# A change to a kernel

A Trainium2 kernel in Tile for eight cores. Each change is traced through the code before it is run; then its result is given, and at the end why.

## The inputs

From the reference program:

~~~python
D_MODEL = 2048
BATCH = 1
SEQ = 256
DEPTH = 1
CHUNK = 64
Q_BLOCK = 128
MEM_LEN = 256
EPS = 1e-6
CONV_WIDTH = 1024
SHORT_CONV_K = 3
DIFF_HEADS = 8
DIFF_QK_DIM = 64
DIFF_V_DIM = 2 * DIFF_QK_DIM
DIFF_QK_WIDTH = DIFF_HEADS * 2 * DIFF_QK_DIM
DIFF_WIDTH = DIFF_HEADS * DIFF_V_DIM
CROSS_HEADS = 4
CROSS_HEAD_DIM = 256
CROSS_WIDTH = CROSS_HEADS * CROSS_HEAD_DIM
N_BRANCH = 3
D_FF = 5632
FFN_CONV_K = 3
IN_SPLITS = (CONV_WIDTH, CONV_WIDTH, CONV_WIDTH, DIFF_QK_WIDTH, DIFF_QK_WIDTH, DIFF_WIDTH, CROSS_WIDTH)
IN_WIDTH = sum(IN_SPLITS)
IN_OFFSETS = tuple(int(o) for o in np.cumsum(IN_SPLITS)[:-1])
kernel_name = "hybrid_gated_conv_diffattn_memxattn_block"
_drawn_inputs = setup_float32
def setup_float32(seed: int = 0) -> dict:
    key = jax.random.key(0)
    ks = jax.random.split(key, 26)
    def nrm(k, shape, scale):
        return jax.random.normal(k, shape, jnp.float32) * scale
    def gain(k, shape):
        return 1.0 + 0.05 * jax.random.normal(k, shape, jnp.float32)
    L, D = DEPTH, D_MODEL
    return {
        "x": nrm(ks[0], (BATCH, SEQ, D), 1.0),
        "mem": nrm(ks[1], (BATCH, MEM_LEN, D), 1.0),
        "g_mix_pre": gain(ks[2], (L, D)),
        "w_in": nrm(ks[3], (L, D, IN_WIDTH), D ** -0.5),
        "w_gate": nrm(ks[4], (L, D, N_BRANCH * D), D ** -0.5),
        "b_gate": nrm(ks[5], (L, N_BRANCH * D), 0.02),
        "conv_w": nrm(ks[6], (L, SHORT_CONV_K, CONV_WIDTH), SHORT_CONV_K ** -0.5),
        "w_conv_out": nrm(ks[7], (L, CONV_WIDTH, D), CONV_WIDTH ** -0.5),
        "lambda_q1": nrm(ks[8], (L, DIFF_QK_DIM), 0.1),
        "lambda_k1": nrm(ks[9], (L, DIFF_QK_DIM), 0.1),
        "lambda_q2": nrm(ks[10], (L, DIFF_QK_DIM), 0.1),
        "lambda_k2": nrm(ks[11], (L, DIFF_QK_DIM), 0.1),
        "g_diff_sub": gain(ks[12], (L, DIFF_V_DIM)),
        "w_diff_out": nrm(ks[13], (L, DIFF_WIDTH, D), DIFF_WIDTH ** -0.5),
        "g_mem": gain(ks[14], (L, D)),
        "w_mem_kv": nrm(ks[15], (L, D, 2 * CROSS_WIDTH), D ** -0.5),
        "w_cross_out": nrm(ks[16], (L, CROSS_WIDTH, D), CROSS_WIDTH ** -0.5),
        "w_o": nrm(ks[17], (L, D, D), D ** -0.5),
        "g_mix_post": gain(ks[18], (L, D)),
        "g_ffn_pre": gain(ks[19], (L, D)),
        "w_up": nrm(ks[20], (L, D, 2 * D_FF), D ** -0.5),
        "ffn_conv_w": nrm(ks[21], (L, FFN_CONV_K, 2 * D_FF), FFN_CONV_K ** -0.5),
        "w_down": nrm(ks[22], (L, D_FF, D), D_FF ** -0.5),
        "g_ffn_post": gain(ks[23], (L, D)),
    }
def setup_float32(seed=0):
    import zlib
    import numpy as np
    out = dict(_drawn_inputs(seed))
    spreads = {}
    factors = {'b_gate': 8.0, 'lambda_k1': 8.0, 'lambda_q2': 8.0, 'g_mem': 8.0}
    for name, (base, spread) in spreads.items():
        noise = np.random.default_rng([zlib.crc32(name.encode()), seed]).standard_normal(out[name].shape)
        drawn = base * np.exp(spread * noise) if base else spread * noise
        out[name] = __import__('jax').numpy.asarray(drawn.astype(out[name].dtype))
    for name, factor in factors.items():
        out[name] = (out[name] * factor).astype(out[name].dtype)
    return out
def setup_inputs():
    return {k: jnp.asarray(v).astype(jnp.bfloat16) for k, v in setup_float32(0).items()}
~~~

## The kernel

This version passes the check below.

~~~python
from contextlib import ExitStack
from concourse import bass, mybir
from concourse.libnrt import PhysicalAddress, get_dma_mask_from_physical, logical_to_physical_core_id
from concourse.masks import make_identity
BF = mybir.dt.bfloat16
F32 = mybir.dt.float32
ACT = mybir.ActivationFunctionType
ALU = mybir.AluOpType
AX = mybir.AxisListType
GROUPS = [list(range(8))]
EPS = 1e-6
def input_shard_spec():
    ax = ("core_a", "core_b", "hbm")
    return {
        "x": (None, None, ax),
        "mem": (None, None, ax),
        "g_mem": (None, ax),
        "conv_w": (None, None, ax),
        "w_conv_out": (None, None, ax),
        "w_diff_out": (None, None, ax),
        "w_cross_out": (None, None, ax),
        "w_o": (None, None, ax),
        "w_down": (None, None, ax),
        "g_ffn_post": (None, ax),
        "g_mix_post": (None, ax),
    }
def kernel(tc, ins, outs):
    nc = tc.nc
    V, S, G, T, SY = nc.vector, nc.scalar, nc.gpsimd, nc.tensor, nc.sync
    es = ExitStack()
    es.enter_context(tc.manual_schedule(engines={mybir.EngineType.PE, mybir.EngineType.DVE, mybir.EngineType.Activation, mybir.EngineType.Pool}))
    P = es.enter_context(tc.tile_pool(name="persist", bufs=1))
    PS = es.enter_context(tc.tile_pool(name="ps", bufs=8, space=bass.MemoryType.PSUM))
    def psum(dtype=F32):
        n = 512 if dtype == F32 else 1024
        return PS.tile([128, n], dtype, tag="ps", name="ps")
    def tt(out, a, b, op, eng=None):
        return (eng or V).tensor_tensor(out=out, in0=a, in1=b, op=op)
    def ts(out, a, s1, s2, op0, op1=None):
        if op1 is None:
            return V.tensor_scalar(out=out, in0=a, scalar1=s1, scalar2=None, op0=op0)
        return V.tensor_scalar(out=out, in0=a, scalar1=s1, scalar2=s2, op0=op0, op1=op1)
    def stt(out, a, s, b, op0, op1):
        return V.scalar_tensor_tensor(out=out, in0=a, scalar=s, in1=b, op0=op0, op1=op1)
    def act(out, a, f, **kw):
        return S.activation(out=out, in_=a, func=f, **kw)
    pid = SY.partition_id()
    pair_col = pid * 128 + (pid % 2) * 896
    GX = P.tile([128, 40, 256], BF, name="GX")
    Gt = GX[:, 0:24, :].rearrange("p (b r) f -> p b r f", b=3)
    Mt = GX[:, 24:40, :].rearrange("p (r h) (j f) -> p r h j f", h=2, j=2)
    G01 = GX[:, 0:32, :].rearrange("p (g h r) (c f) -> p g h r c f", g=2, h=2, c=2)
    G2 = GX[:, 32:40, :].rearrange("p a b -> p (a b)").rearrange("p (h r f) -> p h r f", h=2, r=8)
    def ga(b, r, h):
        return G2[:, h, r, :] if b == 2 else G01[:, b // 3, h, r, b % 3, :]
    Zt = P.tile([128, 8, 2, 2, 128], BF, name="Zt")
    Sx = P.tile([128, 2, 256], F32, name="Sx")
    STG = P.tile([128, 2, 8, 1], F32, name="STG")
    STB = P.tile([128, 2, 8, 2], F32, name="STB")
    STX = P.tile([128, 2, 8, 2], F32, name="STX")
    msx = P.tile([128, 2], F32, name="msx")
    WO3 = P.tile([128, 24, 256], BF, name="wout")
    w_out = [WO3[:, i * 8:i * 8 + 8, :] for i in range(3)]
    X2 = WO3[:, 0:16, :].rearrange("p (r t) f -> p r t f", t=2)
    w_o = P.tile([128, 16, 256], BF, name="wo")
    Ft = w_o.rearrange("p (r t) f -> p r t f", t=2)
    SSx = P.tile([128, 2, 8, 2], F32, name="SSx")
    GH = P.tile([128, 4, 256], BF, name="GH")
    w_up = [P.tile([128, 8, 1408], BF, name="wup0"), None]
    xg2 = P.tile([128, 16, 256], BF, name="xg2")
    PT = P.tile([128, 128], F32, name="PT")
    PRa = P.tile([18, 128], BF, name="PRa")
    PRm = P.tile([16, 128], BF, name="PRm")
    PRb = P.tile([64, 128], BF, name="PRb")
    idb = P.tile([128, 128], BF, name="idb")
    idf = P.tile([128, 128], F32, name="idf")
    onesf = P.tile([128, 128], F32, name="onesf")
    onesb = P.tile([128, 128], BF, name="onesb")
    rbc = P.tile([128, 256], F32, name="rbc")
    rA = P.tile([128, 2, 128], BF, name="rA")
    r2 = P.tile([128, 2, 128], F32, name="r2")
    rT = P.tile([128, 2], F32, name="rT")
    half = P.tile([128, 8], F32, name="halfc")
    xoT = P.tile([128, 2, 256], BF, name="xoT")
    gpost = P.tile([128, 256], BF, name="gpost")
    gates = P.tile([128, 6, 256], BF, name="gates")
    mT = P.tile([128, 2, 2, 128], BF, name="mT")
    zb = P.tile([128, 2, 2, 128], BF, name="zb")
    qz = P.tile([128, 2, 256], BF, name="qz")
    kT = P.tile([128, 256], BF, name="kT")
    XV = P.tile([128, 256], BF, name="XV")
    xq = P.tile([128, 256], BF, name="xq")
    kc = P.tile([128, 256], BF, name="kc")
    XM = P.tile([128, 256], BF, name="XM")
    ccn = P.tile([128, 256], BF, name="ccn")
    cvn = P.tile([128, 256], BF, name="cvn")
    GW = P.tile([128, 48, 256], BF, name="GW")
    w_g = [GW[:, i * 16:i * 16 + 16, :] for i in range(3)]
    w_dn = GW[:, 0:40, :].rearrange("p (b c) n -> p b c n", b=5)
    w_dh = GW[:, 40:44, :]
    xg = P.tile([128, 16, 256], BF, name="xg")
    h2 = xg.rearrange("p a f -> p (a f)").rearrange("p (h k f) -> p h k f", h=2, k=16)
    ot = xg.rearrange("p a f -> p (a f)").rearrange("p (t d) -> p t d", t=2)
    ecm = tc.tile_pool(name="early", bufs=1)
    E = ecm.__enter__()
    xo = E.tile([128, 2, 256], BF, name="xo")
    memo = E.tile([128, 2, 256], BF, name="memo")
    lam4 = E.tile([1, 4, 64], BF, name="lam4")
    w_pr = [E.tile([128, 16, 256], BF, name=f"wpr{i}") for i in range(3)]
    w_cb = E.tile([128, 16, 128], BF, name="wcb")
    R = [E.tile([128, 2, 256], BF, name=f"rp{i}") for i in range(4)]
    w_pr.append(E.tile([128, 16, 256], BF, name="wpr3"))
    moT = E.tile([128, 2, 256], BF, name="moT")
    memT = GX[:, 24:40, :]
    inflight = []
    params = []
    win = [6.0]
    SYNC = mybir.DependencyInfo(mybir.DependencyClass.Sync, mybir.DependencyReason.DATA)
    def wload(out, in_, cost):
        ins_ = SY.dma_start(out=out, in_=in_)
        tot = cost
        for prev, c in reversed(inflight):
            if tot + c > win[0]:
                tc.add_manual_dep(ins_.ins, prev, SYNC, reason="bounded prefetch")
                break
            tot += c
        inflight.append((ins_.ins.name, cost))
        if params:
            params.pop(0)()
    def load_row(eng, dst, n):
        eng.dma_start(out=dst, in_=ins[n][0].rearrange("(a b) -> a b", b=128))
    def load_pair(i, part=range(4)):
        src_, off = ((ins["w_in"], 3072), (ins["w_in"], 5120), (ins["w_mem_kv"], 0), (ins["w_in"], 1024))[i]
        src = src_[0].rearrange("(k p) c -> p k c", p=128)[:, :, bass.ds(pair_col + off, 256)]
        for q in part:
            ks = slice(q * 4, q * 4 + 4) if i else slice(q % 2 * 8 + q // 2, q % 2 * 8 + 8, 2)
            wload(w_pr[i][:, ks], src[:, ks], 0.79)
    def load_cb():
        src = ins["w_in"][0].rearrange("(k p) c -> p k c", p=128)[:, :, bass.ds(pid * 128, 128)]
        for q in range(4):
            wload(w_cb[:, q * 4:q * 4 + 4], src[:, q * 4:q * 4 + 4], 0.73)
    def load_gate(i):
        src = ins["w_gate"][0].rearrange("(k p) c -> p k c", p=128)[:, :, bass.ds(pid * 256 + i * 2048, 256)]
        for q in range(4):
            wload(w_g[i][:, q * 4:q * 4 + 4], src[:, q * 4:q * 4 + 4], 0.79)
    R_MIX, R_MEM, R_FFN, R_BG, R_CW, R_SUB, R_GO, R_FG, R_FV, R_FH, R_GF = 0, 16, 32, 64, 70, 73, 74, 76, 91, 106, 109
    S.dma_start(out=xo[:], in_=ins["x"][0].rearrange("(t p) d -> p t d", p=128))
    load_row(S, PRa[0:16], "g_mix_pre")
    S.dma_start(out=PRa[16:18], in_=ins["g_mem"][0].rearrange("(a b) -> a b", b=128))
    make_identity(nc, idb[:])
    V.memset(PRb[:], 0.0)
    V.memset(onesf[:], 1.0)
    make_identity(nc, idf[:])
    G.memset(half[:], -0.5)
    V.memset(onesb[:], 1.0)
    V.memset(qz[64:128, 0, :], 0.0)
    V.memset(qz[0:64, 1, :], 0.0)
    B0 = 64
    fcw = ins["ffn_conv_w"][0].rearrange("t (h c) -> t h c", h=2)
    def prow(r, n, src):
        SY.dma_start(out=PRb[r - B0:r - B0 + n, :], in_=src)
    def fold(src):
        return src.rearrange("(a b) -> a b", b=128)
    load_pair(0, (0, 1, 2))
    win[0] = 3.3
    c1cm = tc.collective(replica_groups=GROUPS, sems=80, shared_outs=[X2, Ft, SSx[:], GH[:], STX[:], xg2[:], GX[:], Zt[:], Sx[:], STG[:], STB[:], qz[:], kT[:], XV[:], xq[:], kc[:], XM[:], ccn[:], cvn[:]])
    c1 = c1cm.__enter__()
    sent = {}
    def send(cc, sem, pieces, to=range(8)):
        n_eng = 16 // len(to)
        for arm in tc.SwitchCoreId([mybir.EngineType.Pool], n=256):
            me = arm.logical % 8
            base = arm.logical - me
            phys = [logical_to_physical_core_id(base + r, arm.node_id_4 & 1, trn_type="TRN2") for r in range(8)]
            taken, tr = 0, []
            reach = {d: get_dma_mask_from_physical(phys[me], phys[d]) for d in (me ^ t for t in to)}
            for d in sorted(reach, key=lambda d: bin(reach[d]).count("1")):
                free = reach[d] & ~taken
                mask = sum(1 << e for e in [e for e in range(16) if free >> e & 1][:n_eng])
                taken |= mask
                pa = PhysicalAddress.from_phys(phys[d])
                mine = [(src, bass.Dst(dst, rid=pa.rid, pnc=pa.pnc, write_sem=cc.sems[sem].sem)) for src, dst in pieces(me, d)]
                if len(mine) == 1:
                    tr.append(bass.RemoteDMATransfer(dma_engine_mask=mask, srcs=[mine[0][0]], dsts=[mine[0][1]], alu_op=0))
                else:
                    tr.append(bass.RemoteDMATransfer(dma_engine_mask=mask, pieces=[([bass.Src(s_)], [d_]) for s_, d_ in mine], alu_op=0))
            local = cc.sems[len(cc.sems) // 2 + sem]
            cc.remote_dma_fused(tr, local_sem=local)
        sent[id(cc), sem] = [src for d in range(2) for src, _ in pieces(d, d ^ to[0])]
        return 16
    def finish(cc, sems):
        for sem in sems:
            cc.wait_inc(cc.sems[len(cc.sems) // 2 + sem], 16, acquire_for_writing=sent[id(cc), sem], block_collective=True)
    def allgather(cc, dst, src, sem, acq):
        inc = send(cc, sem, lambda me, d: [(src, dst(me))])
        cc.wait_inc(cc.sems[sem], inc, acquire=[acq])
    def col(r):
        return PT[:, r:r + 1]
    own = E.tile([128, 2, 2], F32, name="own")
    def own_stats(i, src, dve):
        for t in range(2):
            junk = E.tile([128, 256], BF, tag=f"junk{i}", name="junk")
            if dve:
                V.scalar_tensor_tensor(out=junk[:], in0=src[:, t], scalar=1.0, in1=src[:, t], op0=ALU.mult, op1=ALU.mult, accum_out=own[:, i, t:t + 1])
            else:
                act(junk[:], src[:, t], ACT.Square, accum_out=own[:, i, t:t + 1])
    def own_T(src):
        p = psum(BF)
        for j in range(2):
            for t in range(2):
                T.transpose(p[:, j * 256 + t * 128:j * 256 + t * 128 + 128], src[:, t, j * 128:(j + 1) * 128], idb[:])
        return p
    def norm_stat(rc, ms, i):
        sq = E.tile([128, 2], F32, tag="sq", bufs=2, name="sq")
        V.tensor_reduce(out=sq[:], in_=STX[:, i].rearrange("p r t -> p t r"), axis=AX.X, op=ALU.add)
        ts(ms, sq[:], 1.0 / 2048, EPS, ALU.mult, ALU.add)
        tt(rc, ms, half[:, 0:2], ALU.pow, eng=G)
    def bcast(dst, c, n):
        dg = E.tile([128, 2, 128], F32, tag="diag", name="diag")
        for t in range(2):
            ts(dg[:, t, :], idf[:], c[:, t:t + 1], None, ALU.mult)
        p = psum()
        for t in range(2):
            T.matmul(p[:, t * 128:(t + 1) * 128], lhsT=onesf[:], rhs=dg[:, t, :], start=True, stop=True)
        act(dst, p[:, 0:256], ACT.Copy)
    EO = [k for j in range(2) for k in range(j, 16, 2)]
    def proj(w, src, p, cols=slice(0, 128)):
        for k in range(16):
            T.matmul(p, lhsT=w[:, k, cols], rhs=src[:, k, :], start=(k == 0), stop=(k == 15))
    def spin(n):
        w = psum()
        for _ in range(n):
            T.matmul(w[:, 0:128], lhsT=idb[:], rhs=idb[:], start=True, stop=True)
    S.preload_act_table(ACT.Exp)
    spin(24)
    px = [psum(BF) for _ in range(2)]
    for j in range(2):
        for t in range(2):
            T.transpose(px[j][:, t * 128:t * 128 + 128], xo[:, t, j * 128:(j + 1) * 128], idb[:])
    own_stats(0, xo, False)
    V.tensor_copy(out=xoT[:, 0], in_=px[0][:, 0:256])
    inc = send(c1, 16, lambda me, d: [(xoT[:, 0], xg2[:, 2 * me])])
    c1.wait_inc(c1.sems[16], inc, acquire=[xg2[:, 0:16:2]])
    mark = V.tensor_copy(out=xoT[:, 1], in_=px[1][:, 0:256])
    inc = send(c1, 9, lambda me, d: [(xoT[:, 1, 0:128], xg2[:, 2 * me + 1, 0:128])])
    c1.wait_inc(c1.sems[9], inc, acquire=[xg2[:, 1:16:2, 0:128]])
    inc = send(c1, 39, lambda me, d: [(xoT[:, 1, 128:256], xg2[:, 2 * me + 1, 128:256]), (own[:, 0], STX[:, 0, me])])
    c1.wait_inc(c1.sems[39], inc, acquire=[xg2[:, 1:16:2, 128:256], STX[:, 0]])
    inflight.clear()
    inflight.append((mark.ins.name, 9.0))
    wload(memo[:], ins["mem"][0].rearrange("(t p) d -> p t d", p=128), 0.36)
    load_pair(0, (3,))
    load_row(SY, PRm[0:16], "g_ffn_pre")
    for i, n in enumerate(("lambda_q1", "lambda_k1", "lambda_q2", "lambda_k2")):
        G.dma_start(out=lam4[:, i, :], in_=ins[n][:, :])
    G.dma_start(out=PRb[R_SUB - B0:R_SUB - B0 + 1, :], in_=ins["g_diff_sub"][:, :])
    G.dma_start(out=PRb[R_CW - B0:R_CW - B0 + 3, :], in_=ins["conv_w"][0])
    G.dma_start(out=PRb[R_GO - B0:R_GO - B0 + 2, :], in_=fold(ins["g_mix_post"][0]))
    params += [lambda i=i: prow(R_BG + 2 * i, 2, fold(ins["b_gate"][0][bass.ds(pid * 256 + i * 2048, 256)])) for i in range(3)]
    params.append(lambda: prow(R_GF, 2, fold(ins["g_ffn_pre"][0][bass.ds(pid * 256, 256)])))
    for r, h in ((R_FG, 0), (R_FV, 1)):
        for t in range(3):
            params.append(lambda r=r, h=h, t=t: prow(r + 5 * t, 5, fold(fcw[t, h, bass.ds(pid * 704, 640)])))
    for h in range(2):
        params.append(lambda h=h: SY.dma_start(out=PRb[R_FH - B0:R_FH - B0 + 3, h * 64:h * 64 + 64], in_=fcw[:, h, bass.ds(pid * 704 + 640, 64)]))
    load_pair(1)
    load_pair(2)
    load_pair(3)
    load_cb()
    load_gate(1)
    load_gate(2)
    load_gate(0)
    for i, n in ((1, "w_diff_out"), (2, "w_cross_out"), (0, "w_conv_out")):
        src = ins[n][0].rearrange("(k p) c -> p k c", p=128)
        for q in range(2):
            wload(w_out[i][:, q * 4:q * 4 + 4], src[:, q * 4:q * 4 + 4], 0.79)
    wov = ins["w_o"][0].rearrange("(k p) c -> p k c", p=128)
    for q in range(4):
        wload(w_o[:, q * 4:q * 4 + 4], wov[:, q * 4:q * 4 + 4], 0.79)
    upv = ins["w_up"][0].rearrange("(k p) c -> p k c", p=128)
    def load_up_a():
        for k in range(0, 16, 2):
            for lo, off in ((0, 0), (768, 5632)):
                wload(w_up[k // 8][:, k % 8:k % 8 + 2, lo:lo + 384], upv[:, k:k + 2, bass.ds(pid * 704 + off, 384)], 0.59)
    def load_up_b():
        for k in range(0, 16, 2):
            for lo, n, off, c in ((384, 320, 384, 0.5), (1152, 256, 5632 + 384, 0.4)):
                wload(w_up[k // 8][:, k % 8:k % 8 + 2, lo:lo + n], upv[:, k:k + 2, bass.ds(pid * 704 + off, n)], c)
            if k % 4 == 2:
                wload(w_up[k // 8][:, k % 8 - 2:k % 8 + 2, 704:768], upv[:, k - 2:k + 2, bass.ds(pid * 704 + 5632 + 640, 64)], 0.37)
    ptp = psum(BF)
    T.transpose(ptp[:, 0:18], PRa[:], idb[0:18, 0:18])
    V.tensor_copy(out=PT[:, 0:18], in_=ptp[:, 0:18])
    spin(40)
    def scale_x(j, tok):
        for i, k in enumerate(range(j, 16, 2)):
            if i % 3 < 2:
                ts(xg[:, k, tok], xg2[:, k, tok], col(R_MIX + k), None, ALU.mult)
            else:
                act(xg[:, k, tok], xg2[:, k, tok], ACT.Copy, scale=col(R_MIX + k))
    scale_x(0, slice(0, 256))
    pp = psum()
    def pair0(ks, tok, cs=range(2)):
        for c in cs:
            for k in ks:
                T.matmul(pp[:, c * 256 + tok.start:c * 256 + tok.stop], lhsT=w_pr[0][:, k, c * 128:c * 128 + 128], rhs=xg[:, k, tok],
                         start=(k == 0 and c == 0), stop=(k == 15), skip_group_check=True)
    pair0(EO[:8], slice(0, 256), (0,))
    px = own_T(memo)
    pair0(EO[:8], slice(0, 256), (1,))
    own_stats(1, memo, False)
    scale_x(1, slice(0, 128))
    pair0(EO[8:], slice(0, 128))
    for j in range(2):
        ts(moT[:, j], px[:, j * 256:(j + 1) * 256], col(R_MEM + j), None, ALU.mult)
    norm_stat(rT[:], msx[:], 0)
    inc = send(c1, 15, lambda me, d: [(moT.rearrange("p a b -> p (a b)"), memT[:, 2 * me:2 * me + 2].rearrange("p a b -> p (a b)")), (own[:, 1], STX[:, 1, me])])
    c1.wait_inc(c1.sems[15], inc, acquire=[memT, STX[:, 1]])
    scale_x(1, slice(128, 256))
    pair0(EO[8:], slice(128, 256))
    rM = E.tile([128, 2], F32, name="rM")
    msm = E.tile([128, 2], F32, name="msm")
    rmb = E.tile([128, 256], F32, name="rmb")
    lp = E.tile([1, 2, 64], F32, name="lp")
    ls = E.tile([1, 2], F32, name="ls")
    le = E.tile([1, 4], F32, name="le")
    nlam = E.tile([128, 1], F32, name="nlam")
    vv = E.tile([128, 2, 128], BF, name="vv")
    pd = E.tile([128, 2, 2, 256], BF, name="pd")
    G.memset(pd[:], 0.0)
    def pair_mm(i, src):
        ps2 = psum()
        for c in range(2):
            proj(w_pr[i], src, ps2[:, c * 256:(c + 1) * 256], slice(c * 128, c * 128 + 128))
        return ps2
    def pair_send(i, ps2, rb, dsts, acq):
        tt(R[i][:], ps2[:].rearrange("p (c f) -> p c f", c=2), rb[:].unsqueeze(1).broadcast_to([128, 2, 256]), ALU.mult)
        inc = send(c1, 10 + i, lambda me, d: dsts(me % 2, R[i][:, d % 2]), to=[0, 1])
        c1.wait_inc(c1.sems[10 + i], inc, acquire=acq)
    bcast(rbc[:], rT, "r")
    ptp = psum(BF)
    T.transpose(ptp[:, 0:16], PRm[:], idb[0:16, 0:16])
    pair_send(0, pp, rbc, lambda kind, r: [(r[0:64], qz[0:64, 0]), (r[64:128], qz[64:128, 1])] if kind == 0 else [(r, kT[:])], [qz[:], kT[:]])
    V.tensor_copy(out=PT[:, 32:48], in_=ptp[:, 0:16])
    for i in range(2):
        tt(lp[:, i, :], lam4[:, 2 * i, :], lam4[:, 2 * i + 1, :], ALU.mult)
    V.tensor_reduce(out=ls[:], in_=lp[:], axis=AX.X, op=ALU.add)
    act(le[:, 0:2], ls[:], ACT.Exp)
    tt(le[:, 2:3], le[:, 1:2], le[:, 0:1], ALU.subtract)
    ts(le[:, 2:3], le[:, 2:3], -0.2, None, ALU.add)
    hb = P.tile([128, 6], F32, name="hb")
    ggo = P.tile([128, 2], F32, name="ggo")
    go5 = P.tile([128, 2], F32, name="go5")
    HS = [slice(0, 128), slice(128, 256)]
    gps = {}
    def gate_mm(b, h, p=None, js=range(2)):
        p = gps[b, h] = gps.get((b, h)) or (psum() if p is None else p)
        for j in js:
            for k in range(16):
                T.matmul(p[:, j * 128:(j + 1) * 128], lhsT=w_g[b][:, k, j * 128:(j + 1) * 128], rhs=xg[:, k, HS[h]],
                         start=(k == 0), stop=(k == 15))
    def gate_ev(b, h):
        gt = P.tile([128, 2, 128], F32, tag="gt", bufs=2, name="gth")
        tt(gt[:], gps[b, h][:, 0:256].rearrange("p (j f) -> p j f", j=2), rbc[:, HS[h]].unsqueeze(1).broadcast_to([128, 2, 128]), ALU.mult)
        for j in range(2):
            act(gates[:, b * 2 + j, HS[h]], gt[:, j], ACT.Tanh, scale=0.5, bias=hb[:, b * 2 + j:b * 2 + j + 1])
    def gate_half(b, h):
        gate_mm(b, h)
        gate_ev(b, h)
    pp = pair_mm(1, xg)
    pair_send(1, pp, rbc, lambda kind, r: [(r, XV[:] if kind == 0 else xq[:])], [XV[:], xq[:]])
    pl = psum()
    T.matmul(pl[:, 0:1], lhsT=onesf[0:1, :], rhs=le[:, 2:3], start=True, stop=True)
    V.tensor_copy(out=nlam[:], in_=pl[:, 0:1])
    norm_stat(rM[:], msm[:], 1)
    dgm = E.tile([128, 2, 128], F32, tag="diag", name="dgm")
    for t in range(2):
        ts(dgm[:, t, :], idf[:], rM[:, t:t + 1], None, ALU.mult)
    pscore = []
    for t2 in range(2):
        nk = 128 * (t2 + 1)
        p = psum()
        pv = p.rearrange("p (c k) -> p c k", c=2)
        for c2_ in range(2):
            T.matmul(pv[:, c2_, 0:nk], lhsT=qz[:, c2_, t2 * 128:(t2 + 1) * 128], rhs=kT[:, 0:nk], start=True, stop=True)
        pscore.append(pv)
    mx = E.tile([128, 2, 2], F32, name="mx")
    nb = E.tile([128, 2, 2], F32, name="nb")
    sm = E.tile([128, 2, 2], F32, name="sm")
    rs = E.tile([128, 2, 2], F32, name="rs")
    aa = E.tile([128, 2, 256], BF, name="aa")
    aT = E.tile([128, 2, 256], BF, name="aT")
    def soft(t):
        nk = 128 * (t + 1)
        pv = pscore[t]
        for hh in range(2):
            n = nk - 64 + 64 * hh
            hs = slice(hh * 64, hh * 64 + 64)
            V.tensor_reduce(out=mx[hs, t, :], in_=pv[hs, :, 0:n], axis=AX.X, op=ALU.max)
        ts(nb[:, t, :], mx[:, t, :], -0.125, None, ALU.mult)
        for hh in range(2):
            n = nk - 64 + 64 * hh
            hs = slice(hh * 64, hh * 64 + 64)
            for c in range(2):
                act(pd[hs, t, c, 0:n], pv[hs, c, 0:n], ACT.Exp, scale=0.125, bias=nb[hs, t, c:c + 1], accum_out=sm[hs, t, c:c + 1])
    def soft2(t):
        nk = 128 * (t + 1)
        V.reciprocal(out=rs[:, t, :], in_=sm[:, t, :])
        tt(rs[:, t, 1:2], rs[:, t, 1:2], nlam[:], ALU.mult)
        ta = P.tile([128, 256], F32, tag="gt", bufs=2, name="ta")
        ts(ta[:, 0:nk], pd[:, t, 1, 0:nk], rs[:, t, 1:2], None, ALU.mult)
        stt(aa[:, t, 0:nk], pd[:, t, 0, 0:nk], rs[:, t, 0:1], ta[:, 0:nk], ALU.mult, ALU.add)
    soft(0)
    pm = psum()
    proj(w_pr[2], memT, pm[:, 0:256], slice(0, 128))
    pq = psum()
    for t in range(2):
        T.matmul(pq[:, t * 128:(t + 1) * 128], lhsT=onesf[:], rhs=dgm[:, t, :], start=True, stop=True)
    act(rmb[:], pq[:, 0:256], ACT.Copy)
    proj(w_pr[2], memT, pm[:, 256:512], slice(128, 256))
    soft(1)
    pair_send(2, pm, rmb, lambda kind, r: [(r, kc[:] if kind == 0 else XM[:])], [kc[:], XM[:]])
    soft2(0)
    soft2(1)
    vc = E.tile([128, 2, 128], BF, name="vc")
    def token_major(dst, src):
        p = psum(BF)
        for t in range(2):
            T.transpose(p[:, t * 128:(t + 1) * 128], src[:, t * 128:(t + 1) * 128], idb[:])
        act(dst.rearrange("p a b -> p (a b)"), p[:, 0:256], ACT.Copy)
    so = E.tile([128, 2], F32, name="so")
    ro = E.tile([128, 2], F32, name="ro")
    jk = E.tile([128, 128], BF, name="jk")
    on = E.tile([128, 2, 128], BF, name="on")
    token_major(vv, XV)
    pp = psum()
    proj(w_pr[3], xg, pp[:, 0:256], slice(0, 128))
    def pair3b(ks):
        for k in ks:
            T.matmul(pp[:, 256:512], lhsT=w_pr[3][:, k, 128:256], rhs=xg[:, k, :], start=(k == 0), stop=(k == 15))
    pair3b(range(0, 8))
    p2 = psum(BF)
    T.transpose(p2[:, 0:128], aa[:, 0, 0:128], idb[:])
    for kb in range(2):
        T.transpose(p2[:, 128 + kb * 128:256 + kb * 128], aa[:, 1, kb * 128:(kb + 1) * 128], idb[:])
    V.tensor_copy(out=aT[:, 0, :], in_=p2[:, 0:256])
    V.tensor_copy(out=aT[:, 1, 128:256], in_=p2[:, 256:384])
    So = E.tile([128, 2, 256], F32, name="So")
    p = psum()
    for t2 in range(2):
        T.matmul(p[:, t2 * 256:(t2 + 1) * 256], lhsT=xq[:, t2 * 128:(t2 + 1) * 128], rhs=kc[:], start=True, stop=True)
    act(So.rearrange("p a b -> p (a b)"), p[:], ACT.Copy)
    inc = send(c1, 0, lambda me, d: [(So[:], Sx[:])], to=[1])
    c1.wait_inc(c1.sems[0], inc, acquire=[Sx[:]])
    pair3b(range(8, 16))
    pso = psum()
    for t in range(2):
        for kb in range(t + 1):
            T.matmul(pso[:, t * 128:(t + 1) * 128], lhsT=aT[:, kb, t * 128:(t + 1) * 128], rhs=vv[:, kb, :], start=(kb == 0), stop=(kb == t))
    for t in range(2):
        act(jk[:], pso[:, t * 128:(t + 1) * 128], ACT.Square, accum_out=so[:, t:t + 1])
    ts(so[:], so[:], 1.0 / 128, EPS, ALU.mult, ALU.add)
    tt(ro[:], so[:], half[:, 0:2], ALU.pow, eng=G)
    for t in range(2):
        ts(on[:, t, :], pso[:, t * 128:(t + 1) * 128], ro[:, t:t + 1], 0.8, ALU.mult, ALU.mult)
    pair_send(3, pp, rbc, lambda kind, r: [(r, ccn[:] if kind == 0 else cvn[:])], [ccn[:], cvn[:]])
    cbn = E.tile([128, 256], BF, name="cbn")
    pcb = psum()
    proj(w_cb, xg, pcb[:, 0:256])
    p = psum(BF)
    for t2 in range(2):
        T.transpose(p[:, t2 * 128:(t2 + 1) * 128], on[:, t2, :], idb[:])
    ptp = psum(BF)
    T.transpose(ptp[:, 0:64], PRb[:], idb[0:64, 0:64])
    V.tensor_copy(out=PT[:, 64:128], in_=ptp[:, 0:64])
    ts(hb[:], PT[:, R_BG:R_BG + 6], 0.5, None, ALU.mult)
    ts(go5[:], PT[:, R_GO:R_GO + 2], 0.5, None, ALU.mult)
    tt(ggo[:], go5[:], PT[:, R_GF:R_GF + 2], ALU.mult)
    dT = E.tile([128, 256], BF, name="dT")
    ts(dT[:], p[:, 0:256], col(R_SUB), None, ALU.mult)
    allgather(c1, lambda r: Gt[:, 1, r], dT[:], 1, Gt[:, 1])
    token_major(vc, XM)
    gate_mm(1, 0)
    Ss = E.tile([128, 2, 256], F32, tag="pd", name="Ss")
    cmx = E.tile([128, 2], F32, name="cmx")
    csm = E.tile([128, 2], F32, name="csm")
    pc = Ss
    pb = E.tile([128, 2, 256], BF, name="pb")
    pT = E.tile([128, 2, 256], BF, name="pT")
    uu = E.tile([128, 258], BF, name="uu")
    cT = P.tile([128, 256], BF, name="cT")
    oT = P.tile([128, 256], BF, name="oT")
    G.memset(uu[:, 0:2], 0.0)
    def send_half(b, src, h, sem):
        allgather(c1, lambda r: Gt[:, b, r, HS[h]], src[:, HS[h]], sem, Gt[:, b, :, HS[h]])
    cy = P.tile([128, 256], F32, tag="gt", bufs=2, name="cy")
    for t in range(2):
        tt(Ss[:, t, :], So[:, t, :], Sx[:, t, :], ALU.add)
        V.tensor_reduce(out=cmx[:, t:t + 1], in_=Ss[:, t, :], axis=AX.X, op=ALU.max)
        ts(cmx[:, t:t + 1], cmx[:, t:t + 1], -0.0625, None, ALU.mult)
        act(pc[:, t, :], Ss[:, t, :], ACT.Exp, scale=0.0625, bias=cmx[:, t:t + 1], accum_out=csm[:, t:t + 1])
    tt(cbn[:], pcb[:, 0:256], rbc[:], ALU.mult)
    tt(uu[:, 2:258], ccn[:], cvn[:], ALU.mult)
    V.reciprocal(out=csm[:, 0:1], in_=csm[:, 0:1])
    ts(cy[:], uu[:, 2:258], col(R_CW + 2), None, ALU.mult)
    ts(pb[:, 0, :], pc[:, 0, :], csm[:, 0:1], None, ALU.mult)
    V.reciprocal(out=csm[:, 1:2], in_=csm[:, 1:2])
    stt(cy[:], uu[:, 1:257], col(R_CW + 1), cy[:], ALU.mult, ALU.add)
    ts(pb[:, 1, :], pc[:, 1, :], csm[:, 1:2], None, ALU.mult)
    stt(cy[:], uu[:, 0:256], col(R_CW), cy[:], ALU.mult, ALU.add)
    tt(cT[:], cy[:], cbn[:], ALU.mult)
    gate_mm(2, 0)
    p = psum(BF)
    for kb in range(2):
        for t in range(2):
            T.transpose(p[:, kb * 256 + t * 128:kb * 256 + t * 128 + 128], pb[:, t, kb * 128:(kb + 1) * 128], idb[:])
    act(pT.rearrange("p a b -> p (a b)"), p[:, 0:512], ACT.Copy)
    send_half(0, cT, 0, 3)
    gate_mm(0, 0, js=(0,))
    p = psum()
    for kb in range(2):
        T.matmul(p[:, 0:256], lhsT=vc[:, kb, :], rhs=pT[:, kb, :], start=(kb == 0), stop=(kb == 1))
    act(oT[:], p[:, 0:256], ACT.Copy)
    gate_mm(0, 0, js=(1,))
    send_half(2, oT, 0, 2)
    gate_ev(1, 0)
    gate_ev(2, 0)
    gate_ev(0, 0)
    for k in range(16):
        ts(xg2[:, k, :], xg2[:, k, :], col(R_FFN + k), None, ALU.mult)
    finish(c1, (16, 9, 39, 15, 10, 11, 12, 13, 0, 1, 2, 3))
    ecm.__exit__(None, None, None)
    L = es.enter_context(tc.tile_pool(name="late", bufs=1, reuse_waits="tile"))
    w_up[1] = L.tile([128, 8, 1408], BF, name="wup1")
    win[0] = 2.6
    load_up_a()
    load_up_b()
    wload(gpost[:], ins["g_ffn_post"][0].partition_broadcast(128), 0.2)
    dnv = ins["w_down"][0].rearrange("(c r) n -> c r n", r=704)
    mps = {}
    def branch(h, b, p):
        if b == 1:
            mps[h] = L.tile([128, 3, 2, 128], F32, tag="mp", bufs=2, name="mp")
        for j in range(2):
            for k in range(8):
                T.matmul(p[:, j * 128:(j + 1) * 128], lhsT=w_out[b][:, k, j * 128:(j + 1) * 128], rhs=Gt[:, b, k, HS[h]],
                         start=(k == 0), stop=(k == 7))
        stt(mps[h][:, b], gates[:, b * 2:b * 2 + 2, HS[h]], 1.0, p[:, 0:256].rearrange("p (j f) -> p j f", j=2), ALU.add, ALU.mult)
    def branch_add(h):
        tt(mps[h][:, 1], mps[h][:, 1], mps[h][:, 2], ALU.add)
    def branch_mm(h, j, p):
        for k in range(8):
            T.matmul(p[:, 0:128], lhsT=w_out[0][:, k, j * 128:(j + 1) * 128], rhs=Gt[:, 0, k, HS[h]],
                     start=(k == 0), stop=(k == 7))
    def branch_out(h, j, p):
        mp = mps[h]
        stt(mp[:, 0, j], gates[:, j, HS[h]], 1.0, p[:, 0:128], ALU.add, ALU.mult)
        tt(mT[:, h, j], mp[:, 1, j], mp[:, 0, j], ALU.add)
        allgather(c1, lambda r: Mt[:, r, h, j], mT[:, h, j], 4 + h + 15 * j, Mt[:, :, h, j])
    branch(0, 1, psum())
    gate_mm(1, 1, js=(0,))
    branch(0, 2, psum())
    branch_add(0)
    gate_mm(1, 1, js=(1,))
    for j in range(2):
        p = psum()
        branch_mm(0, j, p)
        branch_out(0, j, p)
    send_half(2, oT, 1, 17)
    send_half(0, cT, 1, 18)
    gate_ev(1, 1)
    gate_half(2, 1)
    zg = L.tile([128, 2, 2, 128], BF, name="zg")
    epsc = L.tile([128, 1], F32, name="epsc")
    G.memset(epsc[:], EPS)
    prs = []
    rc = L.tile([128, 2], F32, name="rc")
    rq = L.tile([128, 2], F32, name="rq")
    st = L.tile([128, 2, 1], F32, name="st")
    stb = L.tile([128, 2, 2], F32, name="stb")
    B = [psum() for _ in range(8)]
    pm = B[2]
    def wo(h, pz):
        pa = pm[:, h * 4:h * 4 + 4]
        for q in range(2):
            for j in range(2):
                for k in range(q, 16, 2):
                    T.matmul(pz[j][:, 0:128], lhsT=w_o[:, k, j * 128:(j + 1) * 128], rhs=Mt[:, k // 2, h, k % 2, :],
                             start=(k == 0), stop=(k == 15))
        pr = L.tile([128, 3, 2, 128], BF, tag="pr", bufs=2, name="pr")
        prs.append(pr)
        ts(zb[:, h, 0, :], pz[0][:, 0:128], ggo[:, 0:1], None, ALU.mult)
        for j in range(2):
            act(pr[:, 0, j], pz[j][:, 0:128], ACT.Square, scale=0.5)
        ts(zb[:, h, 1, :], pz[1][:, 0:128], ggo[:, 1:2], None, ALU.mult)
        def z_send(j):
            allgather(c1, lambda r: Zt[:, r, h, j], zb[:, h, j], 6 + h + 15 * j, Zt[:, :, h, j])
        z_send(0)
        for j in range(2):
            T.matmul(pa[:, 0:1], lhsT=pr[:, 0, j, :], rhs=onesb[:, 0:1], start=(j == 0), stop=(j == 1))
        V.tensor_copy(out=st[:, h, 0:1], in_=pa[:, 0:1])
        allgather(c1, lambda r: STG[:, h, r, 0:1], st[:, h, 0:1], 23 + h, STG[:, h])
        z_send(1)
    def wo_prod(h, pz):
        pr = prs[h]
        for j in range(2):
            ts(zg[:, h, j, :], pz[j][:, 0:128], go5[:, j:j + 1], None, ALU.mult)
        tt(pr[:, 1], zg[:, h], xoT[:, :, HS[h]], ALU.mult)
        return tt(pr[:, 2], zg[:, h], zg[:, h], ALU.mult)
    def wo_stat2(h):
        pa = pm[:, h * 4:h * 4 + 4]
        for q in (1, 2):
            for j in range(2):
                T.matmul(pa[:, q:q + 1], lhsT=prs[h][:, q, j, :], rhs=onesb[:, 0:1], start=(j == 0), stop=(j == 1))
        V.tensor_copy(out=stb[:, h], in_=pa[:, 1:3])
        allgather(c1, lambda r: STB[:, h, r], stb[:, h], 8 + 6 * h, STB[:, h])
    def combine_pre(h):
        sg = L.tile([128, 4], F32, tag="sg", bufs=2, name="sg")
        V.tensor_reduce(out=sg[:, 0:1], in_=STG[:, h, :, 0], axis=AX.X, op=ALU.add)
        ts(sg[:, 1:2], sg[:, 0:1], 1.0 / 2048, EPS, ALU.mult, ALU.add)
        tt(rc[:, h:h + 1], sg[:, 1:2], half[:, 0:1], ALU.pow, eng=G)
    dgbs = {}
    def combine_dg(h):
        dgbs[h] = L.tile([128, 128], BF, tag="dgb", bufs=2, name="dgb")
        ts(dgbs[h][:], idb[:], rc[:, h:h + 1], None, ALU.mult)
    def combine_mm(h):
        pa = pm[:, 128 + h * 128:256 + h * 128]
        T.matmul(pa, lhsT=onesb[:], rhs=dgbs[h][:], start=True, stop=True)
        act(rA[:, h, :], pa, ACT.Copy)
    def combine2(h, between=()):
        steps = list(between)
        sb = L.tile([128, 2], F32, tag="sb", bufs=2, name="sb")
        tq = L.tile([128, 1], F32, tag="tq", bufs=2, name="tq")
        rch = rc[:, h:h + 1]
        for f in (lambda: V.tensor_reduce(out=sb[:], in_=STB[:, h].rearrange("p r q -> p q r"), axis=AX.X, op=ALU.add),
                  lambda: tt(tq[:], sb[:, 1:2], rch, ALU.mult),
                  lambda: stt(tq[:], sb[:, 0:1], 2.0, tq[:], ALU.mult, ALU.add),
                  lambda: tt(tq[:], tq[:], rch, ALU.mult),
                  lambda: stt(tq[:], tq[:], 1.0 / 2048, msx[:, h:h + 1], ALU.mult, ALU.add)):
            f()
            if steps:
                steps.pop(0)()
        tt(rq[:, h:h + 1], tq[:], half[:, 0:1], ALU.pow, eng=G)
    dgfs = {}
    def combine2b_dg(h):
        dgfs[h] = L.tile([128, 128], F32, tag="dgf", bufs=2, name="dgf")
        ts(dgfs[h][:], idf[:], rq[:, h:h + 1], None, ALU.mult)
    def combine2b(h):
        pa = pm[:, 128 + h * 128:256 + h * 128]
        T.matmul(pa, lhsT=onesf[:], rhs=dgfs[h][:], start=True, stop=True)
        act(r2[:, h, :], pa, ACT.Copy)
    def h2_steps(h, k, n):
        zr = L.tile([128, 4, 128], BF, tag="zr", bufs=2, name="zr")
        zin = Zt[:, k // 2:(k + n) // 2, h]
        return (lambda: tt(zr[:, 0:n].rearrange("p (r j) f -> p r j f", j=2), zin, rA[:, h, :].unsqueeze(1).unsqueeze(1).broadcast_to([128, n // 2, 2, 128]), ALU.mult),
                lambda: tt(h2[:, h, k:k + n, :], zr[:, 0:n], xg2[:, k:k + n, HS[h]], ALU.add))
    def make_h2(h, k, n):
        for f in h2_steps(h, k, n):
            f()
    un = L.tile([128, 11, 258], BF, name="un")
    G.memset(un[:, :, 0:2], 0.0)
    def lw(k, lo):
        return w_up[k // 8][:, k % 8, lo:lo + 128]
    avs = {}
    FG, FV, FH = R_FG, R_FV, R_FH
    class Blk:
        def __init__(self, b, h, p):
            self.b, self.h, self.p = b, h, p
            self.nc_ = 2 if b < 5 else 1
            self.pool = (h, b) in ((0, 0), (0, 1), (0, 2), (0, 3), (1, 0), (1, 1))
            self.taps = ([[col(FG + 5 * t + b) for t in range(3)], [col(FV + 5 * t + b) for t in range(3)]]
                         if b < 5 else [[col(FH + t) for t in range(3)]])
        def s1(self):
            b, o, n = self.b, self.h * 128, self.nc_
            i = 2 * b
            if n == 2:
                tt(un[:, i:i + 2, o + 2:o + 130], self.p.rearrange("p (c f) -> p c f", c=2),
                   r2[:, self.h, :].unsqueeze(1).broadcast_to([128, 2, 128]), ALU.mult)
            else:
                tt(un[:, i, o + 2:o + 130], self.p, r2[:, self.h, :], ALU.mult)
            self.y2 = L.tile([128, 2, 128], BF, tag="y2", bufs=4, name="y2")
            for c in range(n):
                act(self.y2[:, c], un[:, i + c, o + 2:o + 130], ACT.Copy, scale=self.taps[c][2])
        def s2a(self):
            o, n, i = self.h * 128, self.nc_, 2 * self.b
            y = self.y = L.tile([128, 2, 128], F32, tag="y", bufs=4, name="y")
            th = self.th = L.tile([128, 128], F32, tag="th", bufs=4, name="th")
            mine = range(1 if n == 1 or self.pool else 2)
            for t, prev in ((1, self.y2), (0, y)):
                for c in mine:
                    stt(y[:, c], un[:, i + c, o + t:o + t + 128], self.taps[c][t], prev[:, c], ALU.mult, ALU.add)
            if n == 1:
                act(y[0:64, 1], y[64:128, 0], ACT.Copy)
                act(th[0:64], y[0:64, 0], ACT.Tanh, scale=0.5)
                return
            act(th[:], y[:, 0], ACT.Tanh, scale=0.5)
            if self.pool:
                yv = L.tile([128, 2, 128], F32, tag="yv", bufs=3, name="yv")
                for t in range(2):
                    act(yv[:, t], un[:, i + 1, o + t:o + t + 128], ACT.Copy, scale=self.taps[1][t])
                tt(yv[:, 0], yv[:, 0], yv[:, 1], ALU.add, eng=G)
                tt(y[:, 1], yv[:, 0], self.y2[:, 1], ALU.add, eng=G)
        def s2b(self):
            b, h, n, y, th = self.b, self.h, self.nc_, self.y, self.th
            if n == 1:
                stt(th[0:64], th[0:64], 1.0, y[0:64, 0], ALU.add, ALU.mult)
                ah = L.tile([64, 128], BF, tag="ah", bufs=2, name="ah")
                tt(ah[:], th[0:64], y[0:64, 1], ALU.mult)
                allgather(c1, lambda r: GH[64 * (r % 2):64 * (r % 2) + 64, r // 2, HS[h]], ah[:], 28 + h * 4, GH[:, :, HS[h]])
                return
            stt(th[:], th[:], 1.0, y[:, 0], ALU.add, ALU.mult)
            g_ = b // 3
            eng = G if self.pool else V
            if b == 2:
                av = L.tile([128, 128], BF, tag="av2", bufs=2, name="av2")
                tt(av[:], th[:], y[:, 1], ALU.mult, eng=eng)
                allgather(c1, lambda r: G2[:, h, r], av[:], 26 + h * 4, G2[:, h])
            elif (h, g_) == (1, 1):
                av = L.tile([128, 128], BF, tag="av3", bufs=2, name="av3")
                tt(av[:], th[:], y[:, 1], ALU.mult, eng=eng)
                allgather(c1, lambda r: G01[:, g_, h, r, b % 3], av[:], 31 if b == 3 else 37, G01[:, g_, h, :, b % 3])
            else:
                if b in (0, 3):
                    avs[h, g_] = L.tile([128, 2, 128], BF, tag="av", bufs=3, name="av")
                av = avs[h, g_]
                tt(av[:, b % 3], th[:], y[:, 1], ALU.mult, eng=eng)
                if b % 3 == 1:
                    allgather(c1, lambda r: G01[:, g_, h, r], av[:], 25 + h * 4 + g_ * 2, G01[:, g_, h])
    blks = {}
    def s1(h, b):
        blks[h, b] = Blk(b, h, acc(h, b))
        blks[h, b].s1()
    def s2a(h, b):
        blks[h, b].s2a()
    def s2b(h, b):
        blks[h, b].s2b()
    UPB = {(0, 0): (5, 0), (0, 1): (5, 256), (0, 2): (6, 0), (0, 3): (0, 0), (0, 4): (1, 0), (0, 5): (0, 256),
           (1, 0): (7, 0), (1, 1): (5, 0), (1, 2): (6, 256), (1, 3): (3, 0), (1, 4): (4, 0), (1, 5): (7, 256)}
    def acc(h, b):
        i, lo = UPB[h, b]
        return B[i][:, lo:lo + (256 if b < 5 else 128)]
    def up(h, b, ks):
        for c in range(2 if b < 5 else 1):
            for k in ks:
                T.matmul(acc(h, b)[:, c * 128:c * 128 + 128], lhsT=lw(k, c * 768 + b * 128 if b < 5 else 640), rhs=h2[:, h, k, :],
                         start=(k == 0 and (h == 1 or b not in (1, 5)) and c == 0), stop=(k == 15), skip_group_check=True)
    x2T = L.tile([128, 2, 256], BF, name="x2T")
    x2o = L.tile([128, 2, 256], BF, name="x2o")
    zr2 = L.tile([128, 2, 128], F32, name="zr2")
    def x2_step(i):
        hh = i // 2
        if i % 2 == 0:
            tt(zr2[:], zg[:, hh], rA[:, hh, :].unsqueeze(1).broadcast_to([128, 2, 128]), ALU.mult, eng=G)
        else:
            tt(x2T[:, :, HS[hh]], zr2[:], xoT[:, :, HS[hh]], ALU.add, eng=G)
    def fill(n):
        for _ in range(n):
            T.matmul(B[7][:, 384:512], lhsT=idb[:], rhs=idb[:], start=True, stop=True)
    def x2_own(t):
        px = B[4 - t][:, 0:512].bitcast(BF)
        for j in range(2):
            T.transpose(px[:, j * 128:j * 128 + 128], x2T[:, j, HS[t]], idb[:])
        act(x2o[:, t], px[:, 0:256], ACT.Copy)
        allgather(c1, lambda r: X2[:, r, t], x2o[:, t], 33 + 3 * t, X2[:, :, t])
    wo(0, B[0:2])
    branch(1, 1, B[3])
    branch(1, 2, B[4])
    gate_mm(0, 1, B[7])
    for b in range(5):
        src = dnv[:, b * 128:(b + 1) * 128, :].rearrange("c p n -> p c n")
        for q in range(2):
            wload(w_dn[:, b, q * 4:q * 4 + 4], src[:, q * 4:q * 4 + 4], 0.79)
    for h in range(2):
        wload(w_dh[h * 64:h * 64 + 64], dnv[h::2, 640:704, :].rearrange("c p n -> p c n"), 0.37)
    combine_pre(0)
    branch_add(1)
    combine_dg(0)
    combine_mm(0)
    branch_mm(1, 0, B[3])
    gate_ev(0, 1)
    make_h2(0, 0, 2)
    make_h2(0, 2, 2)
    branch_out(1, 0, B[3])
    branch_mm(1, 1, B[4])
    make_h2(0, 4, 4)
    branch_out(1, 1, B[4])
    make_h2(0, 8, 4)
    wo_prod(0, B[0:2])
    x2_step(0)
    x2_step(1)
    make_h2(0, 12, 4)
    for q in range(0, 8, 4):
        for b in range(3):
            up(0, b, range(q, q + 4))
    wo_stat2(0)
    wo(1, B[3:5])
    for b in range(3):
        up(0, b, range(8, 12))
    combine2(0)
    combine2b_dg(0)
    wo_prod(1, B[3:5])
    up(0, 0, range(12, 16))
    up(0, 2, range(12, 16))
    combine2b(0)
    up(0, 1, range(12, 16))
    s1(0, 0)
    wo_stat2(1)
    s1(0, 2)
    for b in range(3, 6):
        up(0, b, range(0, 4))
    combine_pre(1)
    s1(0, 1)
    s2a(0, 0)
    for b in range(3, 6):
        up(0, b, range(4, 8))
    combine_dg(1)
    combine_mm(1)
    for b in range(3, 6):
        up(0, b, range(8, 12))
    x2_step(2)
    x2_step(3)
    s2b(0, 0)
    s2a(0, 2)
    up(0, 3, range(12, 16))
    combine2(1, (lambda: make_h2(1, 0, 4), lambda: s1(0, 3), lambda: make_h2(1, 4, 4)))
    up(0, 4, range(12, 16))
    up(0, 5, range(12, 16))
    x2_own(0)
    x2_own(1)
    s2b(0, 2)
    make_h2(1, 8, 4)
    combine2b_dg(1)
    make_h2(1, 12, 4)
    s1(0, 4)
    s2a(0, 1)
    s1(0, 5)
    s2b(0, 1)
    for q in range(0, 8, 4):
        for b in range(3):
            up(1, b, range(q, q + 4))
    combine2b(1)
    s2a(0, 3)
    up(1, 0, range(8, 16))
    s1(1, 0)
    s2b(0, 3)
    s2a(0, 4)
    up(1, 2, range(8, 16))
    s1(1, 2)
    s2b(0, 4)
    s2a(0, 5)
    s2a(1, 0)
    s2b(0, 5)
    up(1, 1, range(8, 16))
    s1(1, 1)
    s2b(1, 0)
    prev = 2
    for cur, after in ((1, 3), (3, 4), (4, 5)):
        up(1, after, range(16))
        s2a(1, prev)
        s1(1, after)
        s2b(1, prev)
        prev = cur
    s2a(1, 4)
    s2a(1, 5)
    s2b(1, 4)
    s2b(1, 5)
    S.preload_act_table(ACT.Sqrt)
    ov = outs[0][0].rearrange("(t p) d -> p t d", p=128)
    pay = L.tile([128, 2, 256], BF, name="pay")
    ss = L.tile([128, 2, 2], F32, name="ssd")
    G.memset(ss[:], 0.0)
    def down_out(t, p, j0, n, sem):
        jd = L.tile([128, 256], BF, tag="jd", bufs=2, name="jd")
        lo = j0 * 128
        act(jd[:, 0:n * 128], p[:, 0:n * 128], ACT.Square, scale=0.5, accum_out=ss[:, t, j0:j0 + 1])
        stt(pay[:, t, lo:lo + n * 128], p[:, 0:n * 128], 0.5, gpost[:, lo:lo + n * 128], ALU.mult, ALU.mult)
        dst = slice(j0, j0 + n)
        src = ss[:, t, dst]
        inc = send(c1, sem, lambda r, d: [(pay[:, t, lo:lo + n * 128], Ft[:, r, t, lo:lo + n * 128]), (src, SSx[:, t, r, dst])])
        c1.wait_inc(c1.sems[sem], inc, acquire=[Ft[:, :, t, lo:lo + n * 128], SSx[:, t, :, dst]])
    def down0(p):
        for b in range(5):
            for c in range(8):
                T.matmul(p[:, 0:256], lhsT=ga(b, c, 0), rhs=w_dn[:, b, c, :], start=(b == 0 and c == 0), stop=False)
        for c in range(4):
            T.matmul(p[:, 0:256], lhsT=GH[:, c, HS[0]], rhs=w_dh[:, c, :], start=False, stop=(c == 3))
        down_out(0, p, 0, 2, 34)
    def down1(ps):
        def mm(lhsT, rhs, js, **kw):
            for j in js:
                T.matmul(ps[j][:, 0:128], lhsT=lhsT, rhs=rhs[:, j * 128:j * 128 + 128], **kw)
        for b in (2, 0, 1):
            for c in range(8):
                mm(ga(b, c, 1), w_dn[:, b, c, :], (0, 1), start=(b == 2 and c == 0), stop=False)
        for j in range(2):
            for b in (3, 4):
                for c in range(8):
                    mm(ga(b, c, 1), w_dn[:, b, c, :], (j,), start=False, stop=False)
            for c in range(4):
                mm(GH[:, c, HS[1]], w_dh[:, c, :], (j,), start=False, stop=(c == 3))
            down_out(1, ps[j], j, 1, 35 + 3 * j)
    sts = [L.tile([128, 3], F32, name=f"st3_{t}") for t in range(2)]
    def final_stat(t):
        V.tensor_reduce(out=sts[t][:, 0:1], in_=SSx[:, t].rearrange("p r j -> p (r j)"), axis=AX.X, op=ALU.add)
        act(sts[t][:, 2:3], sts[t][:, 0:1], ACT.Sqrt, scale=1.0 / 2048, bias=epsc[:, 0:1])
    def final_rec(t):
        V.reciprocal(out=sts[t][:, 2:3], in_=sts[t][:, 2:3])
    def final(t):
        r = sts[t][:, 2:3]
        ov4 = ot[:, t, :].rearrange("p (r f) -> p r f", f=256)
        tm = L.tile([128, 8, 256], BF, tag="tm", bufs=2, name="tm")
        def out(lo, hi, eng=SY):
            eng.dma_start(out=ov[:, t, lo * 256:hi * 256], in_=ot[:, t, lo * 256:hi * 256])
        ts(tm[:, 7], Ft[:, 7, t], r, None, ALU.mult)
        act(tm[:, 2:4], Ft[:, 2:4, t], ACT.Copy, scale=r)
        act(tm[:, 4:6], Ft[:, 4:6, t], ACT.Copy, scale=r)
        ts(tm[:, 0:2], Ft[:, 0:2, t], r, None, ALU.mult)
        ts(tm[:, 6], Ft[:, 6, t], r, None, ALU.mult)
        for q in (7, 6):
            tt(ov4[:, q], tm[:, q], X2[:, q, t, :], ALU.add, eng=G)
        tt(ov4[:, 0:2], tm[:, 0:2], X2[:, 0:2, t, :], ALU.add)
        if t:
            out(0, 2)
        tt(ov4[:, 2:4], tm[:, 2:4], X2[:, 2:4, t, :], ALU.add)
        out(2 if t else 0, 4)
        if not t:
            final_stat(1)
        tt(ov4[:, 4:6], tm[:, 4:6], X2[:, 4:6, t, :], ALU.add)
        if t:
            out(4, 6)
            out(6, 8, S)
        else:
            final_rec(1)
            out(4, 8)
    down0(psum())
    down1([psum(), psum()])
    final_stat(0)
    final_rec(0)
    final(0)
    final(1)
    finish(c1, (17, 18, 4, 5, 6, 7, 8, 14, 19, 20, 21, 22, 23, 24) + tuple(range(25, 39)))
    c1cm.__exit__(None, None, None)
    es.close()
~~~

## The check

Each version is built for the chip and then run in the instruction-level simulator with its race detector on. The run must end, and the outputs must be finite and agree with the reference within bounds. A version can fail by a data race, a semaphore race, a deadlock, NaN or inf, wrong values, a read of memory that it has not written, or a refusal by the build. The simulator fills memory that was never written with NaN and refuses most reads of bytes that still belong to an earlier tile. Tile gives a tile its slot at its first write; tiles of one tag take their slots in the order in which the code first writes them, while other ready work may be reordered; a deadlock over slots is found when the kernel is built. The race detector takes semaphore waits and drains, with what follows from them, as order. Queue order serves between TensorE's matmuls and transposes, except in the row-tile case below; on another engine it does not order a compute instruction's write after an earlier compute instruction's read, whatever the distance. It also counts as data races, when nothing orders them, two engines on one PSUM bank and 32-partition quadrant, reads included; two matmuls from different row tiles of one tiling mode into one bank and quadrant; and two Pool instructions in which different Q7 cores both read or both write the same 16 partitions, the cores being counted from each operand's start partition. Most reads of SBUF or PSUM bytes last written under another tensor's name are refused, padding included.

## Change 1, to the kernel above

~~~diff
--- before.py
+++ after.py
@@ -869,39 +869,42 @@
     pay = L.tile([128, 2, 256], BF, name="pay")
     ss = L.tile([128, 2, 2], F32, name="ssd")
     G.memset(ss[:], 0.0)
-    def down_out(t, p, j0, n, sem):
+    def down_out(t, p, j, lo, hi, sem):
+        n = hi - lo
         jd = L.tile([128, 256], BF, tag="jd", bufs=2, name="jd")
-        lo = j0 * 128
-        act(jd[:, 0:n * 128], p[:, 0:n * 128], ACT.Square, scale=0.5, accum_out=ss[:, t, j0:j0 + 1])
-        stt(pay[:, t, lo:lo + n * 128], p[:, 0:n * 128], 0.5, gpost[:, lo:lo + n * 128], ALU.mult, ALU.mult)
-        dst = slice(j0, j0 + n)
-        src = ss[:, t, dst]
-        inc = send(c1, sem, lambda r, d: [(pay[:, t, lo:lo + n * 128], Ft[:, r, t, lo:lo + n * 128]), (src, SSx[:, t, r, dst])])
-        c1.wait_inc(c1.sems[sem], inc, acquire=[Ft[:, :, t, lo:lo + n * 128], SSx[:, t, :, dst]])
+        src = ss[:, t, j:j + 1]
+        cols = slice(lo, hi)
+        def square():
+            act(jd[:, 0:n], p[:, 0:n], ACT.Square, scale=0.5, accum_out=src)
+        def scale():
+            stt(pay[:, t, cols], p[:, 0:n], 0.5, gpost[:, cols], ALU.mult, ALU.mult)
+        def y_piece(r):
+            return (pay[:, t, cols], Ft[:, r, t, cols])
+        def s_piece(r):
+            return (src, SSx[:, t, r, j:j + 1])
+        square()
+        scale()
+        inc = send(c1, sem, lambda r, d: [y_piece(r), s_piece(r)])
+        c1.wait_inc(c1.sems[sem], inc, acquire=[Ft[:, :, t, cols], SSx[:, t, :, j:j + 1]])
     def down0(p):
         for b in range(5):
             for c in range(8):
                 T.matmul(p[:, 0:256], lhsT=ga(b, c, 0), rhs=w_dn[:, b, c, :], start=(b == 0 and c == 0), stop=False)
         for c in range(4):
             T.matmul(p[:, 0:256], lhsT=GH[:, c, HS[0]], rhs=w_dh[:, c, :], start=False, stop=(c == 3))
-        down_out(0, p, 0, 2, 34)
+        down_out(0, p, 0, 0, 256, 34)
     def down1(ps):
-        def mm(lhsT, rhs, js, **kw):
-            for j in js:
-                T.matmul(ps[j][:, 0:128], lhsT=lhsT, rhs=rhs[:, j * 128:j * 128 + 128], **kw)
-        for b in (2, 0, 1):
-            for c in range(8):
-                mm(ga(b, c, 1), w_dn[:, b, c, :], (0, 1), start=(b == 2 and c == 0), stop=False)
-        for j in range(2):
-            for b in (3, 4):
+        for j, (lo, hi) in enumerate(((0, 176), (176, 256))):
+            n = hi - lo
+            for b in (2, 0, 1, 3, 4):
                 for c in range(8):
-                    mm(ga(b, c, 1), w_dn[:, b, c, :], (j,), start=False, stop=False)
+                    T.matmul(ps[j][:, 0:n], lhsT=ga(b, c, 1), rhs=w_dn[:, b, c, lo:hi], start=(b == 2 and c == 0), stop=False)
             for c in range(4):
-                mm(GH[:, c, HS[1]], w_dh[:, c, :], (j,), start=False, stop=(c == 3))
-            down_out(1, ps[j], j, 1, 35 + 3 * j)
+                T.matmul(ps[j][:, 0:n], lhsT=GH[:, c, HS[1]], rhs=w_dh[:, c, lo:hi], start=False, stop=(c == 3))
+            down_out(1, ps[j], j, lo, hi, 35 + 3 * j)
     sts = [L.tile([128, 3], F32, name=f"st3_{t}") for t in range(2)]
     def final_stat(t):
-        V.tensor_reduce(out=sts[t][:, 0:1], in_=SSx[:, t].rearrange("p r j -> p (r j)"), axis=AX.X, op=ALU.add)
+        V.tensor_reduce(out=sts[t][:, 0:1], in_=SSx[:, t, :, 0:1 + t], axis=AX.XY, op=ALU.add)
         act(sts[t][:, 2:3], sts[t][:, 0:1], ACT.Sqrt, scale=1.0 / 2048, bias=epsc[:, 0:1])
     def final_rec(t):
         V.reciprocal(out=sts[t][:, 2:3], in_=sts[t][:, 2:3])
~~~

### Trace

1. Hunks in the diff's order.
 - `down_out` takes `j, lo, hi`. It touches `jd`, `ss`, `pay`, `Ft`, `SSx` and semaphores 34, 35 and 38. Its operations move into small local functions.
 - In that function the payload for t=0 drops the second statistic column.
 - `down0` calls `down_out(0, p, 0, 0, 256, 34)`.
 - `down1` splits the columns 176/80 in place of 128/128, and finishes one PSUM bank before starting the other.
 - `final_stat` reduces `SSx[:, t, :, 0:1 + t]` over `AX.XY` in place of a flattened 16-element row.

2. `down_out` by hand for the three calls.
 - (t=0, j=0, 0..256): n=256, `src = ss[:, 0, 0:1]`, `cols` = 0:256.
 - (t=1, j=0, 0..176): n=176, `ss[:, 1, 0:1]`.
 - (t=1, j=1, 176..256): n=80, `ss[:, 1, 1:2]`.
 The widths of `jd[:, 0:n]`, `p[:, 0:n]`, `pay[:, t, cols]` and `gpost[:, cols]` agree in each call, and none exceeds 256. Each accumulator write has its own fp32 column, so no call overwrites a statistic that an earlier send is still reading.

3. Could the local functions bind late and use a later call's values? `square()` and `scale()` run inside the call that defines them. `send` calls `pieces(me, d)` while it traces, and its `sent[...]` list calls `pieces(d, d ^ to[0])` before returning. Each call of `down_out` also has its own scope. The argument r is the sender, so `Ft[:, r, t, cols]` and `SSx[:, t, r, j:j + 1]` land in the sender's slot. The bindings are right.

4. Is every statistic read by `final_stat` written? For t=0 the sends write `SSx[:, 0, r, 0:1]` for r=0..7, and `SSx[:, 0, :, 0:1]` is what is reduced. Column 1 of t=0 is no longer delivered; earlier it carried the zero from `G.memset(ss[:], 0.0)`. The old flattened read would have met unwritten bytes there, but the new slice excludes them. For t=1 semaphore 35 delivers column 0 and semaphore 38 column 1, and the read takes 0:2. All the bytes read are written and named in an `acquire`.

5. Is the reduction legal and equal? The t=0 input is [128, 8, 1] with step 2, and the t=1 input is [128, 8, 2]. Over both free axes these give one value per partition, matching `sts[t][:, 0:1]`. The sums have 8 and 16 terms: the old zeros disappear for t=0, and t=1 is unchanged. Both operands are SBUF fp32 on VectorE, reduced along the free dimension, which is the direction the Trainium skill's VectorE page says that engine can reduce. A refusal of `AX.XY` by the builder has nothing printed to support it.

6. `down1`, PSUM.
 - j=0: the first trip (b=2, c=0) has `start=True` on `ps[0][:, 0:176]`. Trips b=2, 0, 1, 3, 4 give 40 matmuls and the GH loop gives 4, the last with `stop`.
 - j=1: the same 44 go to `ps[1][:, 0:80]`, with its own start at b=2, c=0.
 The two tiles come from separate `psum()` calls and each fills a 2 KiB bank. The Trainium skill's PSUM page says that a first matmul's flag clears bits over its own bank and quadrants only, so neither start disturbs the other group. All 128 output partitions are written, and 176 fp32 columns fit a bank.

7. Do the operands cover the columns? `w_dn` is [128, 5, 8, 256], so `lo:hi` = 0:176 and 176:256 partition n exactly. `w_dh` is [128, 4, 256], cut the same way. The halves' loads, `w_dn[:, b, q * 4:q * 4 + 4]`, bring full 256-column rows. The stationary `ga(b, c, 1)` for b=2 is `G2[:, 1, c]`; for b=0 it is `G01[:, 0, 1, c, 0]`, for b=4 `G01[:, 1, 1, c, 1]`. The contraction sum per output column is the same 44 terms in the same order as before: 2, 0, 1, 3, 4, GH. Values are preserved.

8. Does the new order race on a bank? While ScalarE and VectorE read `ps[0]` in `down_out(1, ps[0], 0, ...)`, TensorE writes `ps[1]`, a different bank. The reads of `ps[0]` follow its last matmul through Tile's dependencies, and the ScalarE and VectorE reads of one bank are serialised by Tile. Slots: the code first writes the down0 tile, then `ps[0]`, then `ps[1]`, the same order as their `psum()` calls. `ps[1]` is now first written after the first down_out, but it waits only on releases of the old `B` tiles, whose readers all stand earlier. No cycle over slots appears.

9. Can the sends hang? Semaphores 34, 35 and 38 each get one send and one `wait_inc`, and the calls keep the order 34, 35, 38. TensorE work for j=1 waits on no arrival of 35, so every core reaches its 38 send. `finish(c1, ... range(25, 39))` covers all three local semaphores. Each source list in `sent` is the new one, so the acquisition for writing covers the narrowed statistic.

10. Could a remote write reach `Ft` too early? `Ft` lies over `w_o`, last read in `wo(1, B[3:5])`. A core's first send in `down_out` depends on the gathered blocks, GH among them, from every core. Those blocks rest on each core's own up products, issued later on its TensorE than `wo(1)`, and matmuls there complete in program order. In j=0 of t=1 the GH loop still precedes the send, so this causal chain stands. The two `Ft` column ranges, 0:176 and 176:256, are disjoint and cover the row.

11. Piece shapes: 352 and 160 bytes per partition plus a 4-byte statistic. A 4-byte piece beside a wider one was already sent at 35, and bf16 starts at byte 352 are element-aligned. `jd` has two buffers and three uses, each writing before anything else touches the tile; `final` reads `Ft[:, q, t]` across all 256 columns after the acquires.

12. Weighing. The riskiest access is the unflattened read of `SSx` with column 1 of t=0 undelivered; `SSx[:, t, :, 0:1 + t]` closes it by taking only that column which the sends fill. The bank groups, send counts and column cover close too. What remains is a small doubt over the builder's handling of the two-axis reduction. The forecast is a pass.

Verdict before the run: it passes the check (chance of passing: 90 in 100).

### Result

The version passed the check.

## Why change 1 passed

A near version read memory that it had not written, or went out of bounds:

~~~text
concourse.bass_interp.WorkerFailure: Worker process crashed during simulation: 1 (exit code 1), 3 (exit code 1), 4 (exit code 1), 6 (exit code 1), 8 (exit code 1)
Worker 1 raised RuntimeError: Attempt to read data for sbuf tensor SSx_113 (id: 15) accessed memory that's partially uninitialized
(The other workers' errors are in this exception's `raised`, and on stderr.)
~~~

From that version to this one:

~~~diff
--- before.py
+++ after.py
@@ -905,5 +905,5 @@
     sts = [L.tile([128, 3], F32, name=f"st3_{t}") for t in range(2)]
     def final_stat(t):
-        V.tensor_reduce(out=sts[t][:, 0:1], in_=SSx[:, t].rearrange("p r j -> p (r j)"), axis=AX.X, op=ALU.add)
+        V.tensor_reduce(out=sts[t][:, 0:1], in_=SSx[:, t, :, 0:1 + t], axis=AX.XY, op=ALU.add)
         act(sts[t][:, 2:3], sts[t][:, 0:1], ACT.Sqrt, scale=1.0 / 2048, bias=epsc[:, 0:1])
     def final_rec(t):
~~~

`SSx` has shape [128, 2, 8, 2], and remote sends alone fill it. After the change `down_out` delivers one column per call: `(src, SSx[:, t, r, j:j + 1])`. For t=0 the only call has j=0, so `SSx[:, 0, :, 1]` never gets a byte. Before, `dst = slice(j0, j0 + n)`, 0:2 for t=0, sent both columns, the second being the zero left by `G.memset(ss[:], 0.0)`.

The near version kept `SSx[:, t].rearrange("p r j -> p (r j)")`. For t=0 that reads 16 values per partition, 8 of them unwritten, and its message names `SSx_113` as "partially uninitialized". The message names the tensor only; the t=0 column is the one the code leaves unfilled. This version reads `SSx[:, t, :, 0:1 + t]`: 8 delivered values for t=0, and for t=1 all 16, filled by semaphores 35 and 38. The check's rule against reading unwritten memory decides the case. Nothing is lost, since the omitted terms were zeros.

The uneven split also holds: 176 and 80 columns cover 256, each part has its own bank and 44 matmuls, and the slices `lo:hi` match in `w_dn`, `w_dh`, `pay` and `Ft`.

On a chip. No chip run of this version is shown, and a pass in the simulator leaves that open.

The trace in hindsight. The forecast was right. Step 4 decided it: it found column 1 of t=0 undelivered, said the flattened read "would have met unwritten bytes there", and closed the risk with the narrowed slice. The near version's message bears that out. Step 10 is loose: it puts the up products later than `wo(1, B[3:5])`, but those of `up(0, b, ...)` for b = 0 to 2 and k = 0 to 7 are issued before it; each block's last products, k = 12 to 15, come after it, so the chain holds. The other steps hold: recounted, 40 + 4 matmuls per part, 8 and 16 reduction terms, and 352 and 160 bytes all stand. Steps 5 and 12 left open whether the builder takes `AX.XY`; the result settles that it does here.

To carry over. When a send is narrowed to fewer columns of a gathered buffer, check that every later reduction reads only the delivered columns, including a column that earlier carried just zeros.
